# A change to a kernel

A Trainium2 kernel in raw Bass. Each change is traced through the code before it is run; then its result is given, and at the end why.

## The inputs

From the reference program:

~~~python
D_MODEL = 1024
BATCH = 1
SEQ = 512
DEPTH = 1
S5_GROUPS = 16
S5_GROUP_DIM = 16
S5_WIDTH = S5_GROUPS * S5_GROUP_DIM
S5_STATE = 64
S5_DT_MIN = 1e-3
S5_DT_MAX = 1e-1
MLSTM_HEADS = 4
MLSTM_HEAD_DIM = 96
MLSTM_WIDTH = MLSTM_HEADS * MLSTM_HEAD_DIM
MLSTM_CHUNK = 128
CONV_WIDTH = 4
FOX_HEADS = 6
FOX_HEAD_DIM = 64
FOX_WIDTH = FOX_HEADS * FOX_HEAD_DIM
FOX_BLOCK = 128
N_BRANCHES = 3
FFN_HIDDEN = -(-8 * D_MODEL // (3 * 256)) * 256
EPS = 1e-6
IN_SIZES = (S5_WIDTH,
            MLSTM_WIDTH,
            MLSTM_WIDTH,
            MLSTM_WIDTH,
            MLSTM_HEADS,
            MLSTM_HEADS,
            FOX_WIDTH,
            FOX_WIDTH,
            FOX_WIDTH,
            FOX_HEADS,
            N_BRANCHES * D_MODEL)
N_IN = S5_WIDTH + 3 * MLSTM_WIDTH + 2 * MLSTM_HEADS + 3 * FOX_WIDTH + FOX_HEADS + N_BRANCHES * D_MODEL
kernel_name = 'hybrid_s5_mlstm_fox_adaln'
~~~

The reference program's inputs, by name, type and shape:

~~~text
x: float32 [1, 512, 1024]
c: float32 [1, 1024]
mod_w: float32 [1, 1024, 6144]
mod_b: float32 [1, 6144]
norm1_g: float32 [1, 1024]
norm2_g: float32 [1, 1024]
w_in: float32 [1, 1024, 5646]
b_in: float32 [1, 5646]
s5_a_re: float32 [1, 16, 64]
s5_a_im: float32 [1, 16, 64]
s5_log_dt: float32 [1, 16]
s5_b_re: float32 [1, 16, 64, 16]
s5_b_im: float32 [1, 16, 64, 16]
s5_c_re: float32 [1, 16, 16, 64]
s5_c_im: float32 [1, 16, 16, 64]
s5_d: float32 [1, 256]
s5_w_glu: float32 [1, 256, 256]
mlstm_conv_w: float32 [1, 4, 384]
mlstm_conv_b: float32 [1, 384]
mlstm_wq: float32 [1, 4, 96, 96]
mlstm_wk: float32 [1, 4, 96, 96]
mlstm_norm_g: float32 [1, 384]
w_up_s5: float32 [1, 256, 1024]
w_up_mlstm: float32 [1, 384, 1024]
w_up_fox: float32 [1, 384, 1024]
w_out: float32 [1, 1024, 1024]
ffn_w1: float32 [1, 1024, 2816]
ffn_w3: float32 [1, 1024, 2816]
ffn_w2: float32 [1, 2816, 1024]
final_g: float32 [1024]
~~~

## The kernel

This version passes the check below. Parts that the changes do not touch are left out, as marked.

~~~python
import math
from contextlib import ExitStack
import concourse.bass as bass
from concourse import mybir
F32 = mybir.dt.float32
F32R = mybir.dt.float32r
I32 = mybir.dt.int32
ALU = mybir.AluOpType
ACT = mybir.ActivationFunctionType
AX = mybir.AxisListType
P = 128
D = 1024
KB = D // P
L = 512
NT = L // P
# ... lines 16 to 19 left out
NS5 = S5W // GD * NST // P
MH, MD = 4, 96
MW = MH * MD
FH, FD = 6, 64
FW = FH * FD
NEG = -1.0e30
MAGIC = 1.5 * 2.0 ** 23
TWO_PI = 2.0 * math.pi
C1 = 6.28125
C2 = 0.0019352436065673828
C3 = TWO_PI - C1 - C2
TURN = 6.2831850
OFF_MQK = S5W
OFF_MI = S5W + 3 * MW
OFF_MF = OFF_MI + MH
OFF_FQ = OFF_MF + MH
# ... lines 36 to 42 stand in the diff
NA = len(A_CHUNKS)
COL0 = {"u": 0, "mqk": OFF_MQK, "mv": OFF_MQK + MW, "mo": OFF_MQK + 2 * MW,
# ... lines 45 to 50 stand in the diff
S_F2 = S_F1 + 2 * NF
W2K = (8, 8, 6)
HEAD_PARTS = [(0, 0, 0, 96, 0), (1, 0, 96, 128, 0), (1, 1, 0, 64, 32),
              (2, 1, 64, 128, 0), (2, 2, 0, 32, 64), (3, 2, 32, 128, 0)]
PJ = [0, 512, 896, 1152]
def bcast(ap, n):
    return ap.unsqueeze(2).broadcast_to([ap.shape[0], ap.shape[1], n])
def build(nc, x, c, mod_w, mod_b, norm1_g, norm2_g, w_in, b_in, a_re, a_im, log_dt, b_re, b_im,
# ... lines 59 to 61 left out
    with es:
        base = (nc.sbuf_base + 127) // 128 * 128
        KiB = 1024
        def at(name, shape, dt, kib):
            return nc.alloc_sbuf_tensor_at(name, shape, dt, offset=base + int(kib * KiB))
        def sem(name):
            return es.enter_context(nc.semaphore(name))
        small = [0.0]
        def sm(name, cols, dt=F32, parts=P):
            t = at(name, [parts] + list(cols), dt, small[0])
            size = 4
            for n in cols:
                size *= n
            small[0] += (size + 31) // 32 * 32 / KiB
            return t
        ident = sm("ident", [P])
        negmask = sm("negmask", [P])
        ones = sm("ones", [P])
        vec = sm("vec", [P])
        s5c = sm("s5c", [P])
        modc = sm("modc", [48])
# ... lines 83 to 91 stand in the diff
        ngh = sm("ngh", [3])
        ssq = sm("ssq", [NT])
        rstd = sm("rstd", [NT])
        epst = sm("epst", [1])
# ... lines 96 to 106 left out
        rsum = sm("rsum", [NT * FH])
        rinv = sm("rinv", [NT * FH])
        assert small[0] <= 7, small[0]
        h_hi = at("h_hi", [P, KB, L], F32R, 7)
# ... lines 111 to 116 stand in the diff
        whi = at("whi", [P, 3, KB, P], F32R, 55)
        gates = at("gates", [P, 24, L], F32, 67)
        whi_3 = at("whi_3", [P, KB, P], F32R, 67)
        tab_c = at("tab_c", [P, NS5, P], F32, 115)
# ... lines 121 to 133 left out
        xtok = at("xtok", [P, NT, D], F32, 115)
# ... lines 135 to 137 left out
        mqk = at("mqk", [P, 3, L], F32, 125)
# ... lines 139 to 154 left out
        Z = X + 29.5
# ... lines 156 to 164 left out
        modB = at("modB", [P, 4, 2 * D], F32, Z)
        fcum = at("fcum", [10, L], F32, Z + 36.125)
        rows1 = at("rows1", [P, P], F32, Z + 36.125)
        rows2 = at("rows2", [P, P], F32, Z + 36.625)
# ... lines 169 to 180 left out
        modrow = at("modrow", [1, 2, 512], F32, Z + 32.125)
# ... lines 182 to 210 left out
        ps = [es.enter_context(nc.psum_tensor(f"bank{i}", [P, 512], F32)) for i in range(8)]
        s_const = sem("constants_ready")
        s_zero = sem("zeroed_for_dma")
        s_rows = sem("rows2_loaded")
        s_rows1 = sem("rows1_loaded")
        s_ldt = sem("log_dt_repeated")
        s_x = [sem(f"x_loaded{i}") for i in range(NT)]
# ... lines 218 to 220 left out
        w_loaded = [sem(f"w_loaded{i}") for i in range(4)]
        w_hi = sem("w_hi_ready")
        w_lo = sem("w_lo_ready")
        w_mm = sem("w_chunk_multiplied")
# ... lines 225 to 230 stand in the diff
        s_modd = sem("mod_first_summed_dve")
        s_mrow = sem("mod_row_done")
        s_mrowc = sem("mod_row_copied")
        s_mod1 = sem("mod_first_columns")
# ... lines 235 to 238 left out
        s_modc = sem("mod_columns_ready")
# ... lines 240 to 248 left out
        s_scal = sem("s5_scalar_inputs")
        s_trig = sem("s5_trig")
# ... lines 251 to 283 left out
        s_pad = sem("padding_zeroed")
# ... lines 285 to 339 left out
        def w_high(s):
            return whi_3[:] if s == 3 else whi[:, s % 3]
        block = es.enter_context(nc.Block())
        def win_cols(kind, i):
            c0 = COL0[kind] + P * i
            return w_in[:, c0:c0 + P].rearrange("(k p) n -> p k n", p=P)
        def row_view(v, r):
            return v.rearrange("(r n) -> r n", n=P) if r > 1 else v.rearrange("(r n) -> r n", r=1)
        ROWS1 = []
        row = 0
        for v, n in ((norm1_g, 8), (norm2_g, 8), (mod_b, 48), (b_in[0:OFF_MI], 11), (b_in[OFF_FQ:OFF_FF], 9),
                     (b_in[OFF_G:NIN], 24), (None, 12), (conv_b, 3), (norm_g, 3), (s5_d, 2)):
            ROWS1.append((conv_w.rearrange("t (i n) -> (t i) n", n=P) if v is None else row_view(v, n), n, row))
            row += n
        assert row == P
# ... lines 355 to 368 stand in the diff
        KM_AT = (9, 12)
        Y5_AT = (14, 17)
        MQK_AT = [18 + 3 * h for h in range(MH)]
        FOX_AT = 31
        LATE = (2, 4, 3, 5)
# ... lines 374 to 378 left out
        VIN_BANK = ((3, 4), (2, 7))
        Y5_BANK = (3, 4)
# ... lines 381 to 403 stand in the diff
                                  ).then_inc(s_s5w, 16)
            sp_.wait_ge(s_zero, 2)
            for c0, n, at0 in ((OFF_MF, MH, 0), (OFF_FF, FH, MH), (OFF_MI, MH, 32)):
                sp_.dma_start(fbias[at0:at0 + n, :], b_in[c0:c0 + n].rearrange("(n a) -> n a", a=1)
# ... lines 408 to 421 stand in the diff
                            sp_.dma_start(u4[32 * j:32 * j + 32, b::4, :],
# ... lines 423 to 429 left out
                for q in range(max(0, 3 * (s - SLAB_T)), min(32, 3 * (s - SLAB_T) + 3)):
# ... lines 431 to 434 left out
                    k, c0 = q % KB, LATE[q // KB] * D
# ... lines 436 to 475 left out
        def _(pool):
            steps = [0]
            nc.gpsimd.memset(ident[:], 0.0).then_inc(s_const, 1)
            nc.gpsimd.memset(negmask[:], 0.0).then_inc(s_const, 1)
            nc.gpsimd.memset(ones[:], 1.0).then_inc(s_const, 1)
            pool.wait_ge(s_const, 2)
            nc.gpsimd.affine_select(out=ident[:], in_=ident[:], compare_op=ALU.not_equal, fill=1.0, base=0,
# ... lines 483 to 489 stand in the diff
            T = nc.gpsimd.tensor_tensor
            nc.gpsimd.memset(hkr[:], 0.0).then_inc(s_const, 1)
            nc.gpsimd.memset(sst[:, :, :, 0:1], 0.0).then_inc(s_const, 1)
            def link(ins):
                steps[0] += 1
                ins.then_inc(pool_step, 1)
# ... lines 496 to 502 stand in the diff
                link(nc.gpsimd.tensor_scalar(o, a, s1, s2, op0, op1) if op1 is not None
                     else nc.gpsimd.tensor_scalar(o, a, s1, None, op0))
# ... lines 505 to 549 stand in the diff
            for h in range(MH):
# ... lines 551 to 555 left out
            for e in range(2, 18):
                n = e - 11
                if n >= 1:
                    pool.wait_ge(s_sq, n + 1)
                    if n == 1:
                        T(sqa[:], sq[:, 0], sq[:, 1], ALU.add).then_inc(s_sqa, 1)
# ... lines 562 to 568 left out
            for n in range(1, KB - 1):
                pool.wait_ge(s_sq, KB + n + 1)
                if n == 1:
                    T(sqa2[:], sq2[:, 0], sq2[:, 1], ALU.add).then_inc(s_sqa, 1)
                else:
                    pool.wait_ge(s_sqa, KB - 3 + n)
                    T(sqa2[:], sqa2[:], sq2[:, n % 2], ALU.add).then_inc(s_sqa, 1)
        @block.scalar
        def _(act):
            steps = [0]
            def link(ins):
                steps[0] += 1
                ins.then_inc(act_step, 1)
# ... lines 582 to 589 stand in the diff
                          s5_d.rearrange("(i n) -> i n", n=32).unsqueeze(1).broadcast_to([NS5, 4, 32])
                          ).then_inc(s_rows, 16)
            for src, n, r in ROWS1[:5]:
                act.dma_start(rows1[r:r + n, :], src).then_inc(s_rows1, 16)
            act.wait_ge(t_cols, 1)
            A(cf[:], s5c[:, 96:104], ACT.Silu).then_inc(s_cf, 1)
            for t in range(NT):
                act.wait_ge(s_x[t], 16)
                A(xnT[:, 2 * t:2 * t + 2, :].rearrange("p a b -> p (a b)"), xtok[:, t], ACT.Square,
                  accum_out=ssq[:, t:t + 1]).then_inc(s_ssq, 1)
# ... lines 600 to 605 stand in the diff
                link(A(tab_c[:], tab_c[:], ACT.Abs))
                A(tab_c[:], tab_c[:], ACT.Sin, bias=halfpi[:, 0:1], scale=-TURN).then_inc(s_tab, 1)
            def hi(s):
                act.wait_ge(w_loaded[s % 4], SLOT_LOADS[s])
                if s >= 4:
                    act.wait_ge(w_mm, s - 2)
                A(w_high(s), raw[:, s % 4], ACT.Copy).then_inc(w_hi, 1)
            def evac(s):
                kind, i = A_CHUNKS[s]
                src = ps[s % 2]
                act.wait_ge(w_mm, s + 1)
                if kind == "f":
                    act.wait_ge(s_small, 16 * 16)
                    A(fz[:], src[0:36, :], ACT.Identity, bias=fbias[0:36, 0:1]).then_inc(s_evac, 1)
# ... lines 620 to 622 left out
                if kind == "u":
                    A(uj[:, i], src[:].rearrange("p (c j) -> p j c", j=4), ACT.Identity, bias=b).then_inc(s_evac, 1)
                elif kind in ("mqk", "fk"):
                    dst = {"mqk": mqk, "fk": kf}[kind]
                    A(dst[:, i], src[:], ACT.Identity, bias=b).then_inc(s_evac, 1)
                elif kind in ("mv", "fv"):
# ... lines 629 to 631 left out
                    A(vtmp[:, v % 2], src[:], ACT.Identity, bias=b).then_inc(s_evac, 1)
                elif kind == "mo":
# ... lines 634 to 640 stand in the diff
                      bias=bq8[FD:P, i:i + 1], scale=FD ** -0.5).then_inc(s_evac, 1)
                else:
# ... lines 643 to 650 left out
                    A(gates[:, i], src[:], ACT.Tanh, bias=hb[:, i:i + 1], scale=0.5).then_inc(s_evac, 1)
            def v_copy(v):
                act.wait_ge(s_vt, v + 1)
                src = ps[6][:].rearrange("p (t n) -> p t n", n=P)
                if v >= 3:
# ... lines 656 to 662 stand in the diff
                    ins = A(vm[:, :, h, d0:d0 + c1 - c0], src[:, :, c0 - v * P:c1 - v * P], ACT.Copy)
                ins.then_inc(s_vc, 1)
            def fox_copy(n):
                t, h = divmod(n, FH)
# ... lines 667 to 669 left out
                A(pt[:, n % 2, 0:P * (t + 1)], ps[5][:, 0:P * (t + 1)], ACT.Copy).then_inc(s_fc, 1)
            def fox_exp(n):
# ... lines 672 to 677 left out
                ln = P * (t + 1)
                A(pf[:, n % 2, 0:ln], ps[3 + n % 2][:, 0:ln], ACT.Exp, bias=nmx[:, n % 2:n % 2 + 1],
                  accum_out=rsum[:, n:n + 1]).then_inc(s_fe, 1)
            def fox_hi(t):
# ... lines 682 to 697 stand in the diff
                        act.wait_ge(s_hlo, k - 1)
                    A(hs[:, 1], xnT[:, k], ACT.Identity, bias=b, scale=g).then_inc(s_hs, 1)
# ... lines 700 to 708 stand in the diff
                if 3 <= t < NA + 3:
# ... lines 710 to 714 left out
                if t == B_AT + 3:
                    act.wait_ge(s_bt, 4)
                    for g in range(4):
                        q, ut = divmod(g, 2)
                        A(bT[:, q, 4 * ut:4 * ut + 4, :].rearrange("p a b -> p (a b)"), ps[BT_BANK[g]][:],
                          ACT.Copy).then_inc(s_btc, 1)
# ... lines 721 to 772 left out
                if t == 38:
                    act.wait_ge(s_y5, 2)
                    act.wait_ge(s_ms, NT * MH)
                    for i in range(2):
                        A(ys_hi[:, i].rearrange("p (c j) -> p j c", j=4), y5[:, i], ACT.Copy,
                          scale=0.5).then_inc(s_yhi, 1)
# ... lines 779 to 891 left out
        def _(dve):
            V = nc.vector
            steps = [0]
            def link(ins):
                steps[0] += 1
                ins.then_inc(dve_step, 1)
                dve.wait_ge(dve_step, steps[0])
            V.memset(rows2[:], 0.0).then_inc(s_zero, 1)
            V.memset(fbias[:], 0.0).then_inc(s_zero, 1)
            V.memset(epst[:], EPS).then_inc(s_zero, 1)
            V.memset(halfpi[:], math.pi / 2).then_inc(s_zero, 1)
# ... lines 903 to 906 left out
            ins.then_inc(s_zero, 1)
            V.memset(warm2[:], 0.0).then_inc(s_act, 2)
            dve.wait_ge(s_rows, 16 * 5)
            V.tensor_copy(rows2[64:72, :].rearrange("i (g n) -> i g n", g=2),
# ... lines 911 to 916 stand in the diff
                dve.wait_ge(t_cols, 2)
                fq0 = V_BIN + VB["fq"]
                V.tensor_scalar(bq8[:], vec[:, fq0:fq0 + 3], FD ** -0.5, None, ALU.mult).then_inc(s_halfb, 1)
                V.tensor_scalar(ngh[:], vec[:, V_NG:V_NG + 3], 0.5, None, ALU.mult).then_inc(s_halfb, 1)
                g0, o0 = V_BIN + VB["g"], V_BIN + VB["mo"]
                V.tensor_scalar(hb[:, 0:24], vec[:, g0:g0 + 24], 0.5, None, ALU.mult).then_inc(s_halfb, 1)
                V.tensor_scalar(hb[:, 24:27], vec[:, o0:o0 + 3], 0.5, None, ALU.mult).then_inc(s_halfb, 1)
            def c_(n):
                return sp[:, n]
            are, aim, ldt = s5c[:, 0:8], s5c[:, 32:40], s5c[:, 64:72]
            def tt(o, a, b, op):
                link(V.tensor_tensor(o, a, b, op))
            def ts(o, a, s1, s2, op0, op1=None):
                link(V.tensor_scalar(o, a, s1, s2, op0, op1) if op1 is not None
# ... lines 931 to 937 stand in the diff
                ts(r, r, MAGIC, None, ALU.subtract)
                stt(r, tpos[:], f_hi[:, i:i + 1], r, ALU.mult, ALU.subtract)
                stt(r, tpos[:], sp[:, TLO, i:i + 1], r, ALU.mult, ALU.add)
# ... lines 941 to 946 stand in the diff
                tt(c_(PP), c_(EM1), c_(T1), ALU.add)
                tt(c_(QQ), c_(MAG), c_(SN), ALU.mult)
                tt(c_(T1), are, are, ALU.mult)
                tt(c_(T2), aim, aim, ALU.mult)
                tt(c_(DEN), c_(T1), c_(T2), ALU.add)
                link(V.reciprocal(c_(DEN), c_(DEN)))
                tt(c_(T1), c_(PP), are, ALU.mult)
                tt(c_(T2), c_(QQ), aim, ALU.mult)
                tt(c_(CR), c_(T1), c_(T2), ALU.add)
                tt(c_(CR), c_(CR), c_(DEN), ALU.mult)
                tt(c_(T1), c_(QQ), are, ALU.mult)
                tt(c_(T2), c_(PP), aim, ALU.mult)
                tt(c_(CI), c_(T1), c_(T2), ALU.subtract)
                tt(c_(CI), c_(CI), c_(DEN), ALU.mult)
                ts(c_(NCI), c_(CI), -1.0, None, ALU.mult)
                ts(c_(NAI), c_(QQ), -1.0, None, ALU.mult)
                ts(c_(AR), c_(PP), 1.0, None, ALU.add)
# ... lines 964 to 981 left out
            def c_masked():
                dve.wait_ge(s_ct, 1)
                dve.wait_ge(s_bpad, 4)
                for q in range(2):
                    V.tensor_tensor(dall[:, q, :, 0, :], ps[5][:, 256 * q:256 * q + 256].rearrange("n (i p) -> n i p", p=32),
                                    bmask[:, q].unsqueeze(1).broadcast_to([P, NS5, 32]), ALU.mult).then_inc(s_ctc, 1)
# ... lines 988 to 994 stand in the diff
                    dve.wait_ge(s_std, 1)
                    link(V.reciprocal(rstd[:], rstd[:]))
                    for t in range(NT):
                        V.tensor_scalar(xtok[:, t], xtok[:, t], rstd[:, t:t + 1], None, ALU.mult).then_inc(s_xn, 1)
# ... lines 999 to 1006 stand in the diff
                        ins = V.scalar_tensor_tensor(out=part, in0=slab0, scalar=cf[:, k:k + 1], in1=part,
# ... lines 1008 to 1010 left out
                        else:
                            ins.then_inc(s_modd, 1)
            def lo(s):
# ... lines 1014 to 1029 stand in the diff
                    if k:
                        dve.wait_ge(s_hlo, k - 1)
                    link(V.tensor_scalar(hs[:, 0], xnT[:, k], gs1[:, k:k + 1], modc[:, k:k + 1],
                                         ALU.mult, ALU.add))
                dve.wait_ge(s_hhi, k + 1)
                V.tensor_tensor(h_lo[:, k], hs[:, k % 2], h_hi[:, k].bitcast(F32), ALU.subtract).then_inc(s_hlo, 1)
# ... lines 1036 to 1051 left out
            def s5_scan(ut):
                dve.wait_ge(s_rot, ut + 1)
                for i in range(4):
                    decay = sp[:, M4, 4 * ut + i:4 * ut + i + 1].broadcast_to([P, P])
                    cols = slice(i * P, (i + 1) * P)
# ... lines 1057 to 1120 left out
            def m_weight(h):
                for j in range(NT):
                    dve.wait_ge(s_ms, NT * h + j + 1)
                    dve.wait_ge(s_me, NT * h + j + 1)
                    b, c0 = m_bank[j]
# ... lines 1126 to 1153 left out
            def nft_row(t):
                if t >= 2:
                    dve.wait_ge(s_fs, FH * (t - 1))
                ln = P * (t + 1)
# ... lines 1158 to 1240 left out
            for t in range(1, S_F1):
# ... lines 1242 to 1247 left out
                if t in (41, 44):
                    fox_out_copy((t - 41) // 3)
# ... lines 1250 to 1262 stand in the diff
                if t == 4:
                    b_block(1)
# ... lines 1265 to 1446 left out
        def _(pe):
            mm = nc.tensor.matmul
# ... lines 1449 to 1454 left out
            pe.wait_ge(s_rows, 80)
            pe.wait_ge(s_ldt, 1)
            tr(ps[4][:, 0:P], rows2[:], ident[:]).then_inc(t_rows, 1)
            def turn_vectors():
                pe.wait_ge(s_rows1, 16 * len(ROWS1))
                tr(ps[6][:, 0:P], rows1[:], ident[:]).then_inc(t_rows, 1)
            def mod_rows(k):
# ... lines 1462 to 1471 stand in the diff
                    pe.wait_ge(s_xnc, k - 3)
# ... lines 1473 to 1493 stand in the diff
                for j in range(4):
# ... lines 1495 to 1500 stand in the diff
                    turn_vectors()
# ... lines 1502 to 1512 stand in the diff
                    for ut in range(2):
                        c0 = (2 * q + ut) * P
                        ins = tr(ps[5][:, c0:c0 + P], cdup[:, q, ut].rearrange("p a b -> p (a b)"), ident[:])
# ... lines 1516 to 1573 left out
            def m_scores(h):
# ... lines 1575 to 1586 left out
                for j in range(NT):
                    b, c0 = {0: (3, 0), 1: (4, 0), 3: (4, 384), 2: (7, 0)}[j]
                    mm(ps[b][:, c0:c0 + L - P * j], kr[:, h % 2, j * P:(j + 1) * P], qr[:, h % 2, j * P:L],
# ... lines 1590 to 1596 stand in the diff
                    for j in range(t + 1):
                        c0 = PJ[j] + P * (t - j)
                        ins = mm(ps[5][:, t * (MD + 1):(t + 1) * (MD + 1)], pm[:, c0:c0 + P], vm[:, j, h, :],
                                 start=(j == 0), stop=(j == t))
                ins.then_inc(s_mnum, 1)
            def glu(n):
                pe.wait_ge(s_y5l, 16 * 16)
                if n == 0:
                    pe.wait_ge(s_mqkc, 2 * MH)
                    pe.wait_ge(s_late, 2)
                else:
                    pe.wait_ge(s_mp, NT * MH)
# ... lines 1609 to 1621 left out
            def fox_scores(n):
                t, h = divmod(n, FH)
                ln = P * (t + 1)
# ... lines 1625 to 1670 left out
            def late_mod(g):
                pe.wait_ge(s_slabd, KB * (g + 1))
                pe.wait_ge(*((s_mqkc, 2 * 3), (s_mqkc, 2 * 4), (s_md, NT * MH), (s_hm, 2))[g])
                for i in range(KB):
                    ins = mm(ps[LATE_BANK[g]][:, i:i + 1], macc[g][:, i * P:(i + 1) * P], ones[:, 0:1],
                             start=True, stop=True)
                ins.then_inc(s_mcol, 1)
            def jobs(t):
# ... lines 1679 to 1685 stand in the diff
                    pe.wait_ge(s_rt, 1)
                    pe.wait_ge(s_vc, 6)
                    for i in range(NT):
                        ins = tr(ps[6][:, i * 36:(i + 1) * 36], rt[:, i * P:(i + 1) * P], ident[0:36, 0:36])
# ... lines 1690 to 1727 left out
                if t == NA - 1:
# ... lines 1729 to 1738 stand in the diff
            for s in range(2, NA):
                pe.wait_ge(w_lo, s + 1)
# ... lines 1741 to 1858 left out
            for g in range(2 * NT):
                half, t = divmod(g, NT)
                if g == 0:
                    pe.wait_ge(s_col, KB + 4)
                if g == NT:
                    pe.wait_ge(s_sqa, 2 * (KB - 2))
                    pe.wait_ge(s_sq, 2 * KB)
                    for t_ in range(NT):
                        cols = slice(t_ * P, (t_ + 1) * P)
# ... lines 1868 to 1897 left out
~~~

## The check

Each version is built for the chip and then run in the instruction-level simulator with its race detector on. The run must end, and the outputs must be finite and agree with the reference within bounds. A version can fail by a data race, a semaphore race, a deadlock, NaN or inf, wrong values, a read of memory that it has not written, or a refusal by the build. The simulator fills memory that was never written with NaN and refuses most reads of bytes that still belong to an earlier tile. The race detector takes semaphore waits and drains, with what follows from them, as order. Queue order serves between TensorE's matmuls and transposes, except in the row-tile case below; on another engine it does not order a compute instruction's write after an earlier compute instruction's read, whatever the distance. It also counts as data races, when nothing orders them, two engines on one PSUM bank and 32-partition quadrant, reads included; two matmuls from different row tiles of one tiling mode into one bank and quadrant; and two Pool instructions in which different Q7 cores both read or both write the same 16 partitions, the cores being counted from each operand's start partition. A wait on an engine's compute instruction covers its earlier compute instructions. Most reads of SBUF or PSUM bytes last written under another tensor's name are refused, padding included.

## Change 1, to the kernel above

~~~diff
--- before.py
+++ after.py
@@ -36,7 +36,7 @@
 OFF_FF = OFF_FQ + 3 * FW
 OFF_G = OFF_FF + FH
 NIN = OFF_G + 3 * D
-A_CHUNKS = ([("f", 0)] + [("u", i) for i in range(2)] + [("mqk", i) for i in range(3)]
+A_CHUNKS = ([("u", i) for i in range(2)] + [("mqk", i) for i in range(3)] + [("f", 0)]
             + [("mv", i) for i in range(3)] + [("fv", i) for i in range(3)]
             + [("mo", i) for i in range(3)] + [("fq", i) for i in range(3)]
             + [("fk", i) for i in range(3)] + [("g", i) for i in range(24)])
@@ -45,6 +45,7 @@
         "fq": OFF_FQ, "fk": OFF_FQ + FW, "fv": OFF_FQ + 2 * FW, "g": OFF_G}
 V_N1, V_N2, V_MOD, V_BIN, V_CW, V_CB, V_NG, V_D = 0, 8, 16, 64, 108, 120, 123, 126
 VB = {"u": 0, "mqk": 2, "mv": 5, "mo": 8, "fq": 11, "fk": 14, "fv": 17, "g": 20}
+S_F = A_CHUNKS.index(("f", 0))
 S_UP = NA
 S_OUT = S_UP + KB
 S_F1 = S_OUT + KB
@@ -83,9 +84,10 @@
         gs1 = sm("gs1", [KB])
         gs2 = sm("gs2", [KB])
         cf = sm("cf", [KB])
-        sp = sm("sp", [26, NS5])
+        sp = sm("sp", [27, NS5])
         bmask = sm("bmask", [2, 32])
         spi = sm("spi", [NS5], I32)
+        pki = sm("pki", [NS5], I32)
         th_hi_r = sm("th_hi_r", [NS5], F32R)
         fbias = sm("fbias", [1])
         bq8 = sm("bq8", [3])
@@ -111,6 +113,7 @@
         h_lo = at("h_lo", [P, KB, L], F32R, 23)
         m_hi = at("m_hi", [P, KB, L], F32R, 7)
         m_lo = at("m_lo", [P, KB, L], F32R, 23)
+        macc1st = at("macc1st", [P, 1280], F32, 87)
         modA = at("modA", [P, 4, 2 * D], F32, 7)
         raw = at("raw", [P, 4, KB, P], F32, 39)
         wlo = at("wlo", [P, 4, KB, P], F32R, 39)
@@ -225,6 +228,8 @@
         act_step = sem("act_step")
         dve_step = sem("dve_step")
         pool_step = sem("pool_step")
+        s_t3 = sem("s5_exponent_ready")
+        s_mag = sem("s5_decay_ready")
         t_rows = sem("rows_transposed")
         t_cols = sem("columns_copied")
         s_cf = sem("silu_c_ready")
@@ -355,14 +360,15 @@
         SLOT_LOADS = {}
         count = [0, 0, 0, 0]
         for s in range(S_F1):
-            count[s % 4] += 16 * (3 if s == 0 or S_UP <= s < S_OUT else 1)
+            count[s % 4] += 16 * (3 if s == S_F or S_UP <= s < S_OUT else 1)
             SLOT_LOADS[s] = count[s % 4]
         for s in range(S_F1, S_F2 + 24):
             SLOT_LOADS[s] = SLOT_LOADS[s - 4] + 16
         assert S_F1 % 4 == 1 and S_F2 % 4 == 1
         (DT, MAG, EM1, ANG, TH, KQ, SN, SH, CM1, PP, QQ, DEN, CR, CI, T1, T2, THP, TLO, POL,
-         T3, AR, NAI, NCI, M4, PT) = range(25)
-        DVE_COLS = 1536
+         T3, AR, NAI, NCI, M4, PT, PK, PO) = range(27)
+        DVE_COLS = 1280
+        PE_COLS = ((1280, 1792), (1792, 2048))
         C_AT, B_AT = 4, 5
         ANG_AT = {1: (0,), 2: (1, 2, 3), 5: (4, 5, 6, 7)}
         VIN_AT = (8, 10)
@@ -381,23 +387,22 @@
         FBANK = (0, 1, 2, 3, 7, 4, 5, 0)
         @block.sync
         def _(sp_):
-            for t in range(NT):
+            sp_.dma_start(xtok[:, 0], x[0:P, :]).then_inc(s_x[0], 16)
+            sp_.wait_ge(s_zero, 1)
+            sp_.dma_start(rows2[96:104, :], row_view(c[0], 8)).then_inc(s_rows, 16)
+            sp_.dma_start(rows2[0:8, :], a_re.rearrange("(i g) n -> i (g n)", g=2)).then_inc(s_rows, 16)
+            for t in range(1, NT):
                 sp_.dma_start(xtok[:, t], x[t * P:(t + 1) * P, :]).then_inc(s_x[t], 16)
             for k in range(KB):
                 sp_.dma_start((modA, modB)[k // 4][:, k % 4], mod_w[k * P:(k + 1) * P, 0:2 * D]
                               ).then_inc(s_mod0[k], 16)
-                if k == 2:
+                if k == 1:
                     for src, n, r in ROWS1[5:]:
                         sp_.dma_start(rows1[r:r + n, :], src).then_inc(s_rows1, 16)
-                if k == 5:
-                    sp_.wait_ge(s_pad, 1)
-                    for c0, n, at0 in ((OFF_MF, MH, 0), (OFF_FF, FH, MH), (OFF_MI, MH, 32)):
-                        sp_.dma_start(raw[:, 0, :, at0:at0 + n],
-                                      w_in[:, c0:c0 + n].rearrange("(k p) n -> p k n", p=P)).then_inc(w_loaded[0], 16)
-            sp_.dma_start(raw[:, 1], win_cols(*A_CHUNKS[1])).then_inc(w_loaded[1], 16)
+            for s in range(3):
+                sp_.dma_start(raw[:, s], win_cols(*A_CHUNKS[s])).then_inc(w_loaded[s], 16)
             sp_.dma_start(bsrc[:, 0], b_re.rearrange("(i g) n p -> (g n) i p", g=2)).then_inc(s_s5w, 16)
             sp_.dma_start(bsrc[:, 1], b_im.rearrange("(i g) n p -> (g n) i p", g=2)).then_inc(s_s5w, 16)
-            sp_.dma_start(raw[:, 2], win_cols(*A_CHUNKS[2])).then_inc(w_loaded[2], 16)
             for q, src in enumerate((c_re, c_im)):
                 for dup in range(2):
                     sp_.dma_start(cdup[:, q, :, dup, :], src.rearrange("(i g) p n -> (g p) i n", g=8)
@@ -408,14 +413,20 @@
                               ).then_inc(s_small, 16)
             sp_.dma_start(raw[:, 3], win_cols(*A_CHUNKS[3])).then_inc(w_loaded[3], 16)
             sp_.dma_start(wglu[:], w_glu.rearrange("(k p) n -> p k n", p=P)).then_inc(s_small, 16)
-            sp_.wait_ge(s_pad, 2)
+            sp_.wait_ge(s_pad, 1)
             for q, src in enumerate((wq, wk)):
                 for e, (h, _, p0, p1, d0) in enumerate(HEAD_PARTS):
                     sp_.dma_start(wqk[p0:p1, 6 * q + e, :], src[h, d0:d0 + p1 - p0, :]).then_inc(s_small, 16)
             for s in range(4, NA):
                 sp_.wait_ge(w_mm, s - 3)
-                sp_.dma_start(raw[:, s % 4], win_cols(*A_CHUNKS[s])).then_inc(w_loaded[s % 4], 16)
-                if s == 9:
+                if s == S_F:
+                    for c0, n, at0 in ((OFF_MF, MH, 0), (OFF_FF, FH, MH), (OFF_MI, MH, 32)):
+                        sp_.dma_start(raw[:, s % 4, :, at0:at0 + n],
+                                      w_in[:, c0:c0 + n].rearrange("(k p) n -> p k n", p=P)
+                                      ).then_inc(w_loaded[s % 4], 16)
+                else:
+                    sp_.dma_start(raw[:, s % 4], win_cols(*A_CHUNKS[s])).then_inc(w_loaded[s % 4], 16)
+                if s == 8:
                     sp_.wait_ge(s_evac, A_CHUNKS.index(("u", 1)) + 1)
                     for j in range(4):
                         for b in range(4):
@@ -483,7 +494,6 @@
                                     pattern=[[-1, P]], channel_multiplier=1).then_inc(s_const, 1)
             nc.gpsimd.affine_select(out=negmask[:], in_=negmask[:], compare_op=ALU.is_ge, fill=NEG, base=0,
                                     pattern=[[-1, P]], channel_multiplier=1).then_inc(s_const, 1)
-            nc.gpsimd.memset(raw[:, 0], 0.0).then_inc(s_pad, 1)
             nc.gpsimd.iota(tpos[:], pattern=[[4, P]], base=0, channel_multiplier=0,
                            allow_small_or_imprecise_dtypes=True).then_inc(s_const, 1)
             nc.gpsimd.memset(wqk[:], 0.0).then_inc(s_pad, 1)
@@ -496,7 +506,6 @@
                 pool.wait_ge(pool_step, steps[0])
             def c_(n):
                 return sp[:, n]
-            are, aim, ldt = s5c[:, 0:8], s5c[:, 32:40], s5c[:, 64:72]
             def tt(o, a, b, op):
                 link(T(o, a, b, op))
             def ts(o, a, s1, s2, op0, op1=None):
@@ -505,45 +514,29 @@
             def stt(o, a, s1, b, op0, op1):
                 ts(c_(PT), a, s1, None, op0)
                 tt(o, c_(PT), b, op1)
-            def exact_exp(o, om1, src):
+            def decay():
                 ln2_hi, ln2_lo = 0.693359375, math.log(2.0) - 0.693359375
-                ts(c_(T1), src, -200.0, 200.0, ALU.max, ALU.min)
-                ts(c_(KQ), c_(T1), 1.0 / math.log(2.0), MAGIC, ALU.mult, ALU.add)
-                ts(c_(KQ), c_(KQ), MAGIC, None, ALU.subtract)
-                stt(c_(T1), c_(KQ), -ln2_hi, c_(T1), ALU.mult, ALU.add)
-                stt(c_(T1), c_(KQ), -ln2_lo, c_(T1), ALU.mult, ALU.add)
-                ts(c_(POL), c_(T1), 1.0 / math.factorial(8), None, ALU.mult)
-                for n in range(7, 0, -1):
-                    stt(c_(POL), c_(POL), 1.0 / math.factorial(n), c_(T1), ALU.add, ALU.mult)
-                ts(c_(KQ), c_(KQ), 127.0, 0.0, ALU.add, ALU.max)
-                ts(spi[:], c_(KQ), 255.0, float(2 ** 23), ALU.min, ALU.mult)
-                two_k = spi[:].bitcast(F32)
-                stt(o, c_(POL), 1.0, two_k, ALU.add, ALU.mult)
-                if om1 is not None:
-                    tt(om1, c_(POL), two_k, ALU.mult)
-                    stt(om1, two_k, -1.0, om1, ALU.add, ALU.add)
-            pool.wait_ge(t_cols, 1)
-            exact_exp(c_(DT), None, ldt)
-            tt(c_(T3), c_(DT), are, ALU.mult)
-            exact_exp(c_(MAG), c_(EM1), c_(T3))
-            tt(c_(ANG), c_(DT), aim, ALU.mult)
-            ts(c_(KQ), c_(ANG), 1.0 / TWO_PI, MAGIC, ALU.mult, ALU.add)
-            ts(c_(KQ), c_(KQ), MAGIC, None, ALU.subtract)
-            for part in (C1, C2, C3):
-                stt(c_(ANG), c_(KQ), -part, c_(ANG), ALU.mult, ALU.add)
-            nc.gpsimd.tensor_scalar(c_(TH), c_(ANG), -3.1415925, 3.1415925, ALU.max, ALU.min).then_inc(s_scal, 1)
-            pool.wait_ge(s_scal, 1)
-            ts(c_(THP), c_(TH), 1.0 / TWO_PI, None, ALU.mult)
-            link(nc.gpsimd.tensor_copy(th_hi_r[:], c_(THP)))
-            f_hi = th_hi_r[:].bitcast(F32)
-            ts(c_(TLO), f_hi, -C1, None, ALU.mult)
-            tt(c_(TLO), c_(TLO), c_(TH), ALU.add)
-            for part in (C2, C3):
-                stt(c_(TLO), f_hi, -part, c_(TLO), ALU.mult, ALU.add)
-            ts(c_(TLO), c_(TLO), 1.0 / TWO_PI, None, ALU.mult)
-            tt(c_(M4), c_(MAG), c_(MAG), ALU.mult)
-            T(c_(M4), c_(M4), c_(M4), ALU.mult).then_inc(s_scal, 1)
-            pool.wait_ge(s_mod1, 4)
+                ts(c_(T3), c_(T3), -200.0, 200.0, ALU.max, ALU.min)
+                ts(c_(PK), c_(T3), 1.0 / math.log(2.0), MAGIC, ALU.mult, ALU.add)
+                ts(c_(PK), c_(PK), MAGIC, None, ALU.subtract)
+                stt(c_(T3), c_(PK), -ln2_hi, c_(T3), ALU.mult, ALU.add)
+                stt(c_(T3), c_(PK), -ln2_lo, c_(T3), ALU.mult, ALU.add)
+                ts(c_(PO), c_(T3), 1.0 / math.factorial(8), 1.0 / math.factorial(7), ALU.mult, ALU.add)
+                for n in range(6, 0, -1):
+                    tt(c_(PO), c_(PO), c_(T3), ALU.mult)
+                    ts(c_(PO), c_(PO), 1.0 / math.factorial(n), None, ALU.add)
+                tt(c_(PO), c_(PO), c_(T3), ALU.mult)
+                ts(c_(PK), c_(PK), 127.0, 0.0, ALU.add, ALU.max)
+                ts(pki[:], c_(PK), 255.0, float(2 ** 23), ALU.min, ALU.mult)
+                two_k = pki[:].bitcast(F32)
+                stt(c_(MAG), c_(PO), 1.0, two_k, ALU.add, ALU.mult)
+                tt(c_(EM1), c_(PO), two_k, ALU.mult)
+                stt(c_(EM1), two_k, -1.0, c_(EM1), ALU.add, ALU.add)
+                tt(c_(M4), c_(MAG), c_(MAG), ALU.mult)
+                T(c_(M4), c_(M4), c_(M4), ALU.mult).then_inc(s_mag, 1)
+            pool.wait_ge(s_t3, 1)
+            decay()
+            pool.wait_ge(s_mod1, 2)
             pool.wait_ge(s_hlo, KB)
             nc.gpsimd.memset(vm[:, :, :, MD], 1.0).then_inc(s_pad, 1)
             nc.gpsimd.memset(qpad[:], 0.0).then_inc(s_pad, 1)
@@ -582,8 +575,6 @@
                 act.wait_ge(act_step, steps[0])
             A = nc.scalar.activation
             act.wait_ge(s_zero, 1)
-            act.dma_start(rows2[96:104, :], row_view(c[0], 8)).then_inc(s_rows, 16)
-            act.dma_start(rows2[0:8, :], a_re.rearrange("(i g) n -> i (g n)", g=2)).then_inc(s_rows, 16)
             act.dma_start(rows2[32:40, :], a_im.rearrange("(i g) n -> i (g n)", g=2)).then_inc(s_rows, 16)
             act.dma_start(ldt2[64:72, :], log_dt.rearrange("(i g) -> i g", g=2)).then_inc(s_rows, 16)
             act.dma_start(rows2[104:112, :].rearrange("i (j n) -> i j n", n=32),
@@ -600,6 +591,9 @@
             act.wait_ge(s_ssq, NT)
             act.wait_ge(s_zero, 4)
             A(rstd[:], ssq[:], ACT.Sqrt, bias=epst[:, 0:1], scale=1.0 / D).then_inc(s_std, 1)
+            act.wait_ge(s_scal, 1)
+            A(sp[:, SN], sp[:, TH], ACT.Sin).then_inc(s_trig, 1)
+            A(sp[:, SH], sp[:, TH], ACT.Sin, scale=0.5).then_inc(s_trig, 1)
             def tables():
                 act.wait_ge(s_ang, NS5)
                 A(tab_s[:], tab_c[:], ACT.Sin, scale=TURN).then_inc(s_tab, 1)
@@ -634,7 +628,7 @@
                     act.wait_ge(s_halfb, 4)
                     A(mo[:, i], src[:], ACT.Tanh, bias=hb[:, 24 + i:25 + i], scale=0.5).then_inc(s_evac, 1)
                 elif kind == "fq":
-                    act.wait_ge(s_pad, 4)
+                    act.wait_ge(s_pad, 3)
                     A(qpad[0:FD, 2 * i, :], src[0:FD, :], ACT.Identity, bias=bq8[0:FD, i:i + 1],
                       scale=FD ** -0.5)
                     A(qpad[FD:P, 2 * i + 1, :], src[FD:P, :], ACT.Identity,
@@ -656,7 +650,7 @@
                     A(vf[:, :, (v - 3) * P:(v - 2) * P], src, ACT.Copy).then_inc(s_vc, 1)
                     return
                 if v == 0:
-                    act.wait_ge(s_mod1, 4)
+                    act.wait_ge(s_mod1, 2)
                 cuts = sorted({v * P, (v + 1) * P} | {m for m in range(0, MW, MD) if v * P < m < (v + 1) * P})
                 for c0, c1 in zip(cuts, cuts[1:]):
                     h, d0 = divmod(c0, MD)
@@ -682,16 +676,18 @@
                 act.wait_ge(s_foc, t + 1)
                 A(yf_hi[:, :, t * P:(t + 1) * P], fox[:, :, t * P:(t + 1) * P], ACT.Copy).then_inc(s_yhi, 1)
             def row_copy(n):
-                act.wait_ge(s_mrow, 1)
-                A(modrow[:, n, :], ps[4 + n][0:1, :], ACT.Copy).then_inc(s_mrowc, 1)
+                act.wait_ge(s_mrow, n + 1)
+                ln = PE_COLS[n][1] - PE_COLS[n][0]
+                A(modrow[:, n, 0:ln], ps[4 + n][0:1, 0:ln], ACT.Copy).then_inc(s_mrowc, 1)
             for k in range(KB):
                 act.wait_ge(s_xt, k + 1)
                 A(xnT[:, k], ps[k % 4][:], ACT.Copy).then_inc(s_xnc, 1)
+            row_copy(0)
+            row_copy(1)
             hi(0)
-            row_copy(1)
             hi(1)
-            act.wait_ge(s_modc, 2)
             for k in range(KB):
+                act.wait_ge(s_modc, 2 + 2 * (k // 4))
                 b, g = modc[:, k:k + 1], gs1[:, k:k + 1]
                 if k % 2:
                     if k >= 3:
@@ -700,9 +696,6 @@
                 A(h_hi[:, k], xnT[:, k], ACT.Identity, bias=b, scale=g).then_inc(s_hhi, 1)
             hi(2)
             hi(3)
-            act.wait_ge(s_scal, 1)
-            A(sp[:, SN], sp[:, TH], ACT.Sin).then_inc(s_trig, 1)
-            A(sp[:, SH], sp[:, TH], ACT.Sin, scale=0.5).then_inc(s_trig, 1)
             for t in range(1, S_F1):
                 if t >= 4:
                     hi(t)
@@ -911,6 +904,7 @@
                           bcast(ldt2[64:72, :], NST)).then_inc(s_ldt, 1)
             dve.wait_ge(t_rows, 1)
             V.tensor_copy(s5c[:], ps[4][:, 0:P]).then_inc(t_cols, 1)
+            dve.wait_ge(t_cols, 1)
             def vectors():
                 dve.wait_ge(t_rows, 2)
                 V.tensor_copy(vec[:], ps[6][:, 0:P]).then_inc(t_cols, 1)
@@ -931,7 +925,39 @@
                      else V.tensor_scalar(o, a, s1, None, op0))
             def stt(o, a, s1, b, op0, op1):
                 link(V.scalar_tensor_tensor(out=o, in0=a, scalar=s1, in1=b, op0=op0, op1=op1))
+            def exact_exp(o, src):
+                ln2_hi, ln2_lo = 0.693359375, math.log(2.0) - 0.693359375
+                ts(c_(T1), src, -200.0, 200.0, ALU.max, ALU.min)
+                ts(c_(KQ), c_(T1), 1.0 / math.log(2.0), MAGIC, ALU.mult, ALU.add)
+                ts(c_(KQ), c_(KQ), MAGIC, None, ALU.subtract)
+                stt(c_(T1), c_(KQ), -ln2_hi, c_(T1), ALU.mult, ALU.add)
+                stt(c_(T1), c_(KQ), -ln2_lo, c_(T1), ALU.mult, ALU.add)
+                ts(c_(POL), c_(T1), 1.0 / math.factorial(8), None, ALU.mult)
+                for n in range(7, 0, -1):
+                    stt(c_(POL), c_(POL), 1.0 / math.factorial(n), c_(T1), ALU.add, ALU.mult)
+                ts(c_(KQ), c_(KQ), 127.0, None, ALU.add)
+                ts(spi[:], c_(KQ), 0.0, 255.0, ALU.max, ALU.min)
+                ts(spi[:], spi[:], 23, None, ALU.logical_shift_left)
+                two_k = spi[:].bitcast(F32)
+                stt(o, c_(POL), 1.0, two_k, ALU.add, ALU.mult)
+            exact_exp(c_(DT), ldt)
+            V.tensor_tensor(c_(T3), c_(DT), are, ALU.mult).then_inc(s_t3, 1)
+            tt(c_(ANG), c_(DT), aim, ALU.mult)
+            ts(c_(KQ), c_(ANG), 1.0 / TWO_PI, MAGIC, ALU.mult, ALU.add)
+            ts(c_(KQ), c_(KQ), MAGIC, None, ALU.subtract)
+            for part in (C1, C2, C3):
+                stt(c_(ANG), c_(KQ), -part, c_(ANG), ALU.mult, ALU.add)
+            V.tensor_scalar(c_(TH), c_(ANG), -3.1415925, 3.1415925, ALU.max, ALU.min).then_inc(s_scal, 1)
+            dve.wait_ge(s_scal, 1)
+            ts(c_(THP), c_(TH), 1.0 / TWO_PI, None, ALU.mult)
+            link(V.tensor_copy(th_hi_r[:], c_(THP)))
             f_hi = th_hi_r[:].bitcast(F32)
+            ts(c_(TLO), f_hi, -C1, None, ALU.mult)
+            tt(c_(TLO), c_(TLO), c_(TH), ALU.add)
+            for part in (C2, C3):
+                stt(c_(TLO), f_hi, -part, c_(TLO), ALU.mult, ALU.add)
+            V.tensor_scalar(c_(TLO), c_(TLO), 1.0 / TWO_PI, None, ALU.mult).then_inc(s_scal, 1)
+            dve.wait_ge(s_scal, 2)
             def angles(i):
                 r = tab_c[:, i]
                 ts(r, tpos[:], sp[:, THP, i:i + 1], MAGIC, ALU.mult, ALU.add)
@@ -941,6 +967,7 @@
                 V.tensor_scalar(r, r, -0.5, 0.5, ALU.max, ALU.min).then_inc(s_ang, 1)
             def coefficients():
                 dve.wait_ge(s_trig, 2)
+                dve.wait_ge(s_mag, 1)
                 tt(c_(T1), c_(SH), c_(SH), ALU.mult)
                 ts(c_(CM1), c_(T1), -2.0, None, ALU.mult)
                 tt(c_(T1), c_(MAG), c_(CM1), ALU.mult)
@@ -988,7 +1015,6 @@
             def c_power(k):
                 dve.wait_ge(s_ctc, k + 1)
                 times(dall[:, :, :, k], dall[:, :, :, k - 1], AR, NAI, QQ, dx, dy, 32).then_inc(s_ctc, 1)
-            dve.wait_ge(t_cols, 1)
             dve.wait_ge(s_cf, 1)
             for k in range(KB):
                 if k == 1:
@@ -999,8 +1025,8 @@
                 if k == 3:
                     vectors()
                 dve.wait_ge(s_mod0[k], 16)
-                for c0, c1 in ((0, 512), (512, 1024), (1024, DVE_COLS)) if k == KB - 1 else ((0, DVE_COLS),):
-                    part, slab0 = modA[:, 0, c0:c1], (modA, modB)[k // 4][:, k % 4, c0:c1]
+                for c0, c1 in ((0, 512), (1024, DVE_COLS), (512, 1024)) if k == KB - 1 else ((0, DVE_COLS),):
+                    part, slab0 = macc1st[:, c0:c1], (modA, modB)[k // 4][:, k % 4, c0:c1]
                     if k == 0:
                         link(V.tensor_scalar(part, slab0, cf[:, 0:1], None, ALU.mult))
                     else:
@@ -1014,16 +1040,26 @@
                 dve.wait_ge(w_hi, s + 1)
                 V.tensor_tensor(wlo[:, s % 4], raw[:, s % 4], w_high(s).bitcast(F32),
                                 ALU.subtract).then_inc(w_lo, 1)
+            def mod_halves(half):
+                k0 = 4 * half
+                dve.wait_ge(s_mod1, half + 1)
+                pair = modc[:, 0:16].rearrange("p (v k) -> p v k", k=KB)[:, :, k0:k0 + 4]
+                V.tensor_tensor(pair, ps[7 - half][:, 0:16].rearrange("p (v k) -> p v k", k=KB)[:, :, k0:k0 + 4],
+                                vec[:, V_MOD:V_MOD + 16].rearrange("p (v k) -> p v k", k=KB)[:, :, k0:k0 + 4],
+                                ALU.add).then_inc(s_modc, 1)
+                dve.wait_ge(s_modc, 2 * half + 1)
+                V.scalar_tensor_tensor(out=gs1[:, k0:k0 + 4], in0=modc[:, 8 + k0:12 + k0], scalar=1.0,
+                                       in1=vec[:, V_N1 + k0:V_N1 + k0 + 4], op0=ALU.add, op1=ALU.mult
+                                       ).then_inc(s_modc, 1)
+                dve.wait_ge(s_modc, 2 * half + 2)
             lo(0)
-            lo(1)
-            dve.wait_ge(s_mod1, 4)
-            V.tensor_tensor(modc[:, 0:16], ps[7][:, 0:16], vec[:, V_MOD:V_MOD + 16], ALU.add).then_inc(s_modc, 1)
-            dve.wait_ge(s_modc, 1)
-            V.scalar_tensor_tensor(out=gs1[:], in0=modc[:, 8:16], scalar=1.0, in1=vec[:, V_N1:V_N1 + 8],
-                                   op0=ALU.add, op1=ALU.mult).then_inc(s_modc, 1)
-            dve.wait_ge(s_modc, 2)
+            mod_halves(0)
             dve.wait_ge(s_xnc, KB)
             for k in range(KB):
+                if k == 1:
+                    lo(1)
+                if k == 2:
+                    mod_halves(1)
                 if k % 2:
                     dve.wait_ge(s_hs, k // 2 + 1)
                 else:
@@ -1250,13 +1286,11 @@
                 if t >= 4:
                     lo(t)
                 if t == 1:
-                    dve.wait_ge(s_scal, 2)
+                    coefficients()
                     dve.wait_ge(s_const, 6)
                 if t in ANG_AT:
                     for i in ANG_AT[t]:
                         angles(i)
-                if t == 1:
-                    coefficients()
                 if t == 3:
                     b_block(3)
                     b_block(2)
@@ -1462,10 +1496,11 @@
                 pe.wait_ge(s_cf, 1)
                 pe.wait_ge(t_cols, 1)
                 pe.wait_ge(s_mod0[k], 16)
-                ins = mm(ps[5][0:1, :], cf[:, k:k + 1], (modA, modB)[k // 4][:, k % 4, DVE_COLS:2 * D],
-                         start=(k == 0), stop=(k == KB - 1))
-                if k == KB - 1:
-                    ins.then_inc(s_mrow, 1)
+                for n, (c0, c1) in enumerate(PE_COLS):
+                    ins = mm(ps[4 + n][0:1, 0:c1 - c0], cf[:, k:k + 1], (modA, modB)[k // 4][:, k % 4, c0:c1],
+                             start=(k == 0), stop=(k == KB - 1))
+                    if k == KB - 1:
+                        ins.then_inc(s_mrow, 1)
             def x_transposes(k):
                 pe.wait_ge(s_xn, NT)
                 if k >= 4:
@@ -1473,21 +1508,18 @@
                 for t in range(NT):
                     ins = tr(ps[k % 4][:, t * P:(t + 1) * P], xtok[:, t, k * P:(k + 1) * P], ident[:])
                 ins.then_inc(s_xt, 1)
-            def keep_clock(n):
+            def keep_clock(n, bank=6):
                 for _ in range(n):
-                    mm(ps[6][:, 0:2 * P], ident[:], ones[:].unsqueeze(1).broadcast_to([P, 2, P]),
+                    mm(ps[bank][:, 0:2 * P], ident[:], ones[:].unsqueeze(1).broadcast_to([P, 2, P]),
                        start=True, stop=True)
-            def mod_columns(part):
-                pe.wait_ge(s_modd, part + 1)
-                for i in range(4 * part, 4 * part + 4):
-                    ins = mm(ps[7][:, i:i + 1], modA[:, 0, i * P:(i + 1) * P], ones[:, 0:1], start=True, stop=True)
-                ins.then_inc(s_mod1, 1)
-            def mod_row_columns():
-                pe.wait_ge(s_mrowc, 1)
-                for i in range(4):
-                    ins = mm(ps[7][:, 12 + i:13 + i], modrow[:, 1, i * P:(i + 1) * P], ones[0:1, 0:1],
-                             start=True, stop=True)
-                ins.then_inc(s_mod1, 1)
+            def mod_columns(bank, cols):
+                for i in cols:
+                    mm(ps[bank][:, i:i + 1], macc1st[:, i * P:(i + 1) * P], ones[:, 0:1], start=True, stop=True)
+            def mod_row_columns(bank, n, cols):
+                for i in cols:
+                    c0 = i * P - PE_COLS[n][0]
+                    ins = mm(ps[bank][:, i:i + 1], modrow[:, n, c0:c0 + P], ones[0:1, 0:1], start=True, stop=True)
+                return ins
             def b_transposes(g):
                 q, ut = divmod(g, 2)
                 pe.wait_ge(s_bpad, 4)
@@ -1495,6 +1527,7 @@
                     ins = tr(ps[BT_BANK[g]][:, j * P:(j + 1) * P],
                              bpad[:, q, 4 * ut + j].rearrange("n j g p -> n (j g p)"), ident[:])
                 ins.then_inc(s_bt, 1)
+            keep_clock(7)
             for k in range(KB):
                 mod_rows(k)
                 if k == 1:
@@ -1502,11 +1535,19 @@
                 if 1 <= k < 5:
                     x_transposes(2 * k - 2)
                     x_transposes(2 * k - 1)
-            mod_columns(0)
-            mod_columns(1)
-            mod_row_columns()
-            mod_columns(2)
-            keep_clock(2)
+            pe.wait_ge(t_cols, 2)
+            pe.wait_ge(s_modd, 1)
+            mod_columns(7, range(0, 4))
+            pe.wait_ge(s_modd, 2)
+            mod_columns(7, range(8, 10))
+            pe.wait_ge(s_mrowc, 1)
+            mod_row_columns(7, 0, range(10, 12)).then_inc(s_mod1, 1)
+            mod_row_columns(6, 0, range(12, 14))
+            pe.wait_ge(s_modd, 3)
+            mod_columns(6, range(4, 8))
+            pe.wait_ge(s_mrowc, 2)
+            mod_row_columns(6, 1, range(14, 16)).then_inc(s_mod1, 1)
+            keep_clock(2, 3)
             def c_transposes():
                 pe.wait_ge(s_s5w, 16 * 6)
                 for q in range(2):
@@ -1590,7 +1631,7 @@
                        start=True, stop=True).then_inc(s_ms, 1)
             def m_numerators(h):
                 pe.wait_ge(s_mk, NT * (h + 1))
-                pe.wait_ge(s_pad, 3)
+                pe.wait_ge(s_pad, 2)
                 if h < MH - 1:
                     pe.wait_ge(s_mqkc, 2 * (h + 2))
                 for t in range(NT):
@@ -1679,7 +1720,7 @@
                 if t == C_AT:
                     c_transposes()
                 if t == B_AT:
-                    pe.wait_ge(s_modc, 1)
+                    pe.wait_ge(s_modc, 3)
                     for g in range(4):
                         b_transposes(g)
                 if t == 17:
@@ -1729,10 +1770,12 @@
                     fox_pv(22)
                     fox_pv(23)
                     fox_out_transposes(3, 24)
-            pe.wait_ge(w_lo, 2)
+            pe.wait_ge(w_lo, 1)
             for k in range(KB):
                 pe.wait_ge(s_hlo, k + 1)
                 for s in range(2):
+                    if k == 0:
+                        pe.wait_ge(w_lo, s + 1)
                     ins = split_mm(ps[s][:], whi[:, s, k], wlo[:, s, k], h_hi[:, k], h_lo[:, k], k == 0, k == KB - 1)
                     if k == KB - 1:
                         ins.then_inc(w_mm, 1)
~~~

### Trace

1. Hunks in order.
- `A_CHUNKS`: u0, u1, mqk0..2 become chunks 0..4, `f` becomes chunk 5; `S_F` = 5.
- `sp` gains a row, `pki` is new, `macc1st` [P,1280] sits at 87 KiB; `s_t3`, `s_mag` are new.
- `SLOT_LOADS` counts three loads at `S_F`; `DVE_COLS` = 1280; `PE_COLS` is new.
- Sync: two `rows2` loads move in; slots 0..2 load whole chunks; the f columns load into `raw[:, 1]` at s = 5; the `u4` loads move to s = 8.
- Pool: `memset(raw[:, 0])` is removed; only `decay()` stays of the scalar chain; `s_mod1` wait 4 becomes 2.
- `s_pad` waits drop by one on sync, act and PE.
- Act: the two `Sin` move earlier; `row_copy(0)` and `row_copy(1)`; `s_modc` waited per half.
- DVE: takes the scalar chain; sums into `macc1st`; `mod_halves` reads `ps[7]`, `ps[6]`; `coefficients()` moves ahead of `angles`.
- PE: `keep_clock(7)` is added; `mod_rows` writes `ps[4]`, `ps[5]`; columns go to `ps[7]`, `ps[6]`; `keep_clock(2, 3)`; `w_lo` waits are split.

2. Small space. The passing code indexes `bq8[FD:P]` and sizes tiles by columns: four [P] tiles and `s5c` are 512 B each; `sp` grows 32 B, `pki` adds 32 B. The total needs lines 96 to 106, which are left out. `macc1st` spans 87 to 92 KiB, inside `gates` (67 to 115 KiB), at `gates[:, 10..12]`. Its first access is the k = 0 write `V.tensor_scalar(part, slab0, ...)`. Its last readers are PE matmuls before `s_mod1` reaches 2, and gate chunks 31 onward are evacuated behind `w_mm`, a later PE increment. Ordered.

3. `SLOT_LOADS`. Chunks 0..3 give 16 each, s = 4 gives 32 on slot 0, s = 5 gives 16 + 48 = 64 on slot 1, matching three DMAs with `then_inc(w_loaded[s % 4], 16)`. The s = 5 loads follow `wait_ge(w_mm, 2)`, so chunk 1 has been consumed and its load is complete. `hi(5)` waits the full 64.

4. Does the removed memset leave unwritten bytes? At s = 5 the DMAs write columns 0:4, 4:10 and 32:36 of `raw[:, 1]`, and `hi(5)` reads all 128. The rest was written by the chunk 1 load under `raw`. Then `lo(1)` runs `V.tensor_tensor(wlo[:, s % 4], raw[:, s % 4], ...)`. The declarations are `raw = at("raw", [P, 4, KB, P], F32, 39)` and `wlo = at("wlo", [P, 4, KB, P], F32R, 39)`: same offset, same shape. So `lo(1)` writes bytes 43 to 47 KiB under the name `wlo`.

5. Following that through. `w_mm` ≥ 2 follows `pe.wait_ge(w_lo, 2)`, so `lo(1)` is complete before the s = 5 DMAs issue. Those DMAs rewrite 14 of 128 columns per k under `raw`. `hi(5)` runs `A(w_high(s), raw[:, s % 4], ACT.Copy)` and reads columns 10:32 and 36:128, last written as `wlo`. No printed line writes them as `raw` in between; the old f chunk had the Pool memset for that, as the first use of slot 0. The check refuses most reads of bytes last written under another tensor's name, padding included. This read is refused on every schedule that reaches t = 5; `lo(5)` has the same read.

6. What comes before it: `s_pad`. The old order was raw memset 1, `wqk` 2, `vm` 3, `qpad` 4; the new is `wqk` 1, `vm` 2, `qpad` 3. The waits 1, 2 and 3 name the same instructions as before. All increments come from Pool.

7. `s_rows`. Two DMAs from sync and three from act give 80, which both waiters take in full. Sync waits `s_zero` ≥ 1, the `rows2` memset, before writing `rows2`.

8. Bank 6 at the start. `keep_clock(7)` passes 7 as `n`, so seven matmuls write `ps[6][:, 0:256]`. They read `ident` and `ones`; the wait on constants is in lines 1449 to 1454, left out. `turn_vectors` overwrites `ps[6][:, 0:P]` in PE queue order. DVE reads it after `t_rows` ≥ 2, which covers the earlier PE work. The later writes `mod_row_columns(6, ...)` follow `pe.wait_ge(t_cols, 2)`, the increment of that copy.

9. Bank 4. `mod_rows` now writes `ps[4][0:1, 0:512]`; the DVE read `tensor_copy(s5c, ps[4])` is covered by `pe.wait_ge(t_cols, 1)`. Each bank holds one group, started at k = 0. `row_copy(0)` waits `s_mrow` 1 and reads bank 4 while PE may write bank 5; `row_copy(1)` waits 2.

10. Column mapping. `s_modd` order at k = 7: 0:512, 1024:1280, 512:1024. Columns 0..3 wait 1, columns 8, 9 wait 2, columns 4..7 wait 3. Row part 0 covers 1280:1792: i = 10, 11 give offsets 0, 128; i = 12, 13 give 256, 384. Part 1: i = 14, 15 give 0, 128. Bank 7 holds 0..3 and 8..11, which half 0 reads as v = 0, 1, k 0:4; bank 6 holds 4..7 and 12..15 for half 1. DVE reads bank 7 after `s_mod1` 1 while PE writes only banks 6 and 3.

11. Row tiles in bank 6. K = 1 matmuls from `modrow` and K = 128 matmuls from `macc1st` alternate; both start at partition 0, and they differ in tiling mode, while the race counted is between different row tiles of one mode.

12. `keep_clock(2, 3)` writes `ps[3]`, last read by act's `xnT[:, 7]` copy. PE waited `s_mrowc` ≥ 2 just before; `row_copy(1)` is a later act instruction, so that wait covers the copy.

13. `s_modc` and deadlock. Act k = 0..3 waits 2, k = 4..7 waits 4. DVE reaches `mod_halves(1)` at k = 2, after needing `s_hhi` 2 and `s_hs` 1, which act gives under `s_modc` 2. `lo(1)` needs `hi(1)`, issued before act's loop. `b_transposes` waits `s_modc` 3, covering both bank reads. No cycle shows.

14. Scalar chain. DVE writes T3 and increments `s_t3`; Pool rewrites T3 after it and uses PK, PO, PT, `pki`, apart from DVE's T1, KQ, POL, `spi`. `coefficients` waits `s_mag`, carried by the last Pool instruction. Both `s_scal` increments are DVE's, the second after `wait_ge(s_scal, 1)`. `ts(spi[:], spi[:], 23, None, ALU.logical_shift_left)` is a new integer form on DVE; the Trainium skill, page "DVE: scalar operands, raw-bit mode, write accounting and state across instructions", states logical shifts are exact in raw-bit mode. How the builder encodes the immediate is not shown.

15. `u4` at s = 8 waits `s_evac` ≥ 2, now the evacuation of chunk 1. Its allocation is left out.

16. Weighing. Steps 6 to 14 close for the early code, with unseen lines around the constants wait and the shift. Step 5 is certain on every schedule: `hi(5)` reads padding columns of `raw[:, 1]` last written as `wlo` by `lo(1)`. The forecast is a refused read at that instruction.

Verdict before the run: it reads memory that it has not written, or goes out of bounds (chance of passing: 7 in 100).

### Result

The version read memory that it had not written, or went out of bounds.

~~~text
RuntimeError: Attempt to read data for sbuf tensor raw_88 (id: 45) accessed memory that's potentially conflicting with
  - wlo_89 (line 67, 
~~~

## Trying a fix

Steps 4 and 5 found this fault. The message's `raw_88` (id 45) and `wlo_89` are the two tensors at 39 KiB, and line 67 is the allocation in `at`; the rest is cut. Slot 1 needs a fill named `raw` between `w_mm` 2 and the f loads.

~~~diff
--- before.py
+++ after.py
@@ -421,4 +421,5 @@
                 sp_.wait_ge(w_mm, s - 3)
                 if s == S_F:
+                    sp_.wait_ge(s_pad, 4)
                     for c0, n, at0 in ((OFF_MF, MH, 0), (OFF_FF, FH, MH), (OFF_MI, MH, 32)):
                         sp_.dma_start(raw[:, s % 4, :, at0:at0 + n],
@@ -541,4 +542,6 @@
             nc.gpsimd.memset(vm[:, :, :, MD], 1.0).then_inc(s_pad, 1)
             nc.gpsimd.memset(qpad[:], 0.0).then_inc(s_pad, 1)
+            pool.wait_ge(w_mm, 2)
+            nc.gpsimd.memset(raw[:, S_F % 4], 0.0).then_inc(s_pad, 1)
             for h in range(MH):
                 for j in range(NT):
~~~

The memset follows `w_mm` 2, hence `hi(1)`, `lo(1)` and the matmuls on slot 1; `s_pad` 4 puts the three loads after it. Appended last, it leaves the waits 1, 2 and 3 unchanged. No cycle shows: chunks 0 and 1 need neither this memset nor a load of slot 5 onward. The remaining risk is a left-out wait on the f evacuation that still assumes its old place, or a hidden later fault. Chance of passing: 77 in 100.

The patched version passed the check.

The run confirms that the memset of slot 1 and the wait for `s_pad` 4 remove the refused read; the patched version was not run on a chip. The patch cures the fault for the check. The f loads now also wait for the `vm` and `qpad` memsets; putting the fill ahead of those would drop that order, but the `s_pad` counts would then have to be renumbered: 2 for the f loads, 3 for `vm` and 4 for `qpad`. In the forecast, "a load of slot 5 onward" should say chunk 5, which uses slot 1.

## Why change 1 failed

The rule that decides is the check's: most reads of bytes last written under another tensor's name are refused, padding included. In the passing kernel `f` was chunk 0, the first use of slot 0, and `memset(raw[:, 0], 0.0)` filled its padding under `raw` before the loads.

If `split_mm`, whose body is left out, takes the weights as the stationary operand, as its arguments suggest, each weight column feeds only its own output row, and the stale bytes are finite residuals. A chip would likely be unharmed, provided the left-out readers of `fz` ignore rows 10:32; not run.

On a chip. Only the checker objects to this; by the code and the pages no harm to the result on a chip follows (not run).

The trace in hindsight. Step 5 decided it, on the shared offset found in step 4. Steps 2, 8 and 15 rested on left-out lines, and step 14 on the builder's unseen encoding of the shift. The patched version keeps those lines, so the space total, the constants wait, the `u4` move and `logical_shift_left` are settled for the build and simulator only. The trace named no second fault beyond the same read in `lo(5)`, which the memset also covers.

To carry over. When a partly loaded chunk moves to a slot that another tensor name has already written, or its memset is removed, list the columns each reader takes and check that every one was last written under the name being read.
